# A change to a kernel

A Trainium2 kernel in Tile. Each change is traced through the code before it is run; then its result is given, and at the end why.

## The inputs

From the reference program:

~~~python
D_MODEL = 1024
BATCH = 1
SEQ = 512
DEPTH = 1
GRID_W = 64
NA_HEADS = 16
NA_HEAD_DIM = 64
ATTN_W = NA_HEADS * NA_HEAD_DIM
WIN_R = 8
WIN_C = 16
SSD_EXPAND = 2
D_INNER = SSD_EXPAND * D_MODEL
SSD_HEAD_DIM = 64
SSD_HEADS = D_INNER // SSD_HEAD_DIM
SSD_GROUPS = 8
HEADS_PER_GROUP = SSD_HEADS // SSD_GROUPS
D_STATE = 128
CONV_K = 5
CHUNK = 128
CONV_CH = D_INNER + 2 * SSD_GROUPS * D_STATE
NORM_GROUP = D_INNER // SSD_GROUPS
D_FF = 4 * D_MODEL
N_BRANCH = 2
N_IN = 3 * ATTN_W + D_INNER + CONV_CH + 2 * SSD_HEADS + N_BRANCH * D_MODEL
DN_ALPHA = (2 * DEPTH) ** 0.25
DN_BETA = (8 * DEPTH) ** -0.25
LN_EPS = 1e-5
RMS_EPS = 1e-5
kernel_name = "hybrid_natten_ssd_deepnorm_encoder"
~~~

The reference program's inputs, by name, type and shape:

~~~text
x: float32 [1, 512, 1024]
ln0_g: float32 [1024]
ln0_b: float32 [1024]
w_in: float32 [1, 1024, 11328]
conv_w: float32 [1, 5, 4096]
conv_b: float32 [1, 4096]
a_log: float32 [1, 2, 32]
dt_bias: float32 [1, 2, 32]
d_skip: float32 [1, 32]
ssd_norm_w: float32 [1, 2048]
rpb: float32 [1, 16, 15, 31]
w_attn_br: float32 [1, 1024, 1024]
w_ssd_br: float32 [1, 2048, 1024]
b_gate: float32 [1, 2048]
w_o: float32 [1, 1024, 1024]
ln1_g: float32 [1, 1024]
ln1_b: float32 [1, 1024]
w_ff1: float32 [1, 1024, 4096]
w_ff2: float32 [1, 4096, 1024]
ln2_g: float32 [1, 1024]
ln2_b: float32 [1, 1024]
~~~

## The kernel

This version passes the check below. Parts that the changes do not touch are left out, as marked.

~~~python
from contextlib import ExitStack
import numpy as np
import concourse.bass as bass
import concourse.tile as tile
from concourse import mybir
from concourse._compat import with_exitstack
F32 = mybir.dt.float32
F32R = mybir.dt.float32r
I32 = mybir.dt.int32
AF = mybir.ActivationFunctionType
ALU = mybir.AluOpType
PSUM = bass.MemoryType.PSUM
DRAM = bass.MemoryType.DRAM
P = 128
S = 512
D = 1024
NT = S // P
KD = D // P
D_INNER = 2048
D_FF = 4096
NH = 16
HD = 64
GW = 64
G = 8
HPG = 4
SH = 32
CT = 32
OFF_Q, OFF_K, OFF_V, OFF_Z = 0, 1024, 2048, 3072
OFF_X, OFF_B, OFF_C, OFF_DT, OFF_G = 5120, 7168, 8192, 9216, 9280
ALPHA = 2.0 ** 0.25
EPS = 1e-5
RPB_W = 48
BANKS = {"mm": 2, "tr": 2, "cb": 1, "yd": 1, "so": 2}
PC_CW = 0
PC_CB = PC_CW + CT * 5
PC_BG = PC_CB + CT
PC_NW = PC_BG + 16
# ... lines 38 to 41 left out
PC_N = PC_B1 + KD
CC_ID = 0
CC_TF = 128
CC_TB = 256
CC_MI = 384
CC_M0 = 640
CC_N = 896
@with_exitstack
def encoder_layer(ctx, tc, x, w_in, w_attn_br, w_ssd_br, w_o, w_ff1, w_ff2, pcols, rows64,
                  d_skip, ln_rows, rpb_pad, consts, lmask, out, dbg=None):
    nc = tc.nc
    def dump(name, ap):
        if dbg is not None and name in dbg:
            nc.sync.dma_start(dbg[name], ap)
    cp = ctx.enter_context(tc.tile_pool(name="cp", bufs=1))
    wp = ctx.enter_context(tc.tile_pool(name="wp", bufs=2))
    dp = ctx.enter_context(tc.tile_pool(name="dp", bufs=1, space=DRAM))
    psx = ctx.enter_context(tc.tile_pool(name="psx", bufs=1, space=PSUM))
    def split_weights(parts, nk, ncol, name, hi, lo, eng=nc.vector, pool=None, after=None):
        st = (pool or wp).tile([P, nk, ncol], F32, tag="ws", name=f"ws_{name}")
        c = 0
        for src, r0, c0, n in parts:
# ... lines 64 to 75 left out
    def weights(parts, nk, ncol, name, eng=nc.vector, pool=None, after=None):
        hi = (pool or wp).tile([P, nk, ncol], F32R, tag="wh", name=f"wh_{name}")
        lo = (pool or wp).tile([P, nk, ncol], F32R, tag="wl", name=f"wl_{name}")
        return split_weights(parts, nk, ncol, name, hi, lo, eng, pool, after)
    def mm3(o, lh, ll, rh, rl, start, stop):
        nc.tensor.matmul(o, lh, rh, start=start, stop=False)
        nc.tensor.matmul(o, ll, rh, start=False, stop=False)
        nc.tensor.matmul(o, lh, rl, start=False, stop=stop)
    def rsqrt(pool, v, n, name, keep=None):
        vh = pool.tile([P, n], F32, tag="rs_v", bufs=2, name=f"rs_v_{name}")
        nc.vector.tensor_scalar(out=vh, in0=v, scalar1=EPS, scalar2=None, op0=ALU.add)
        vn = pool.tile([P, n], F32, tag="rs_n", bufs=2, name=f"rs_n_{name}")
        nc.vector.tensor_scalar(out=vn, in0=vh, scalar1=-0.5, scalar2=None, op0=ALU.mult)
        y = pool.tile([P, n], F32, tag="rs_y", bufs=2, name=f"rs_y_{name}") if keep is None else keep
        nc.vector.tensor_scalar(out=y.bitcast(I32), in0=vh.bitcast(I32), scalar1=-0.5,
                                scalar2=float(0x5F3759DF), op0=ALU.mult, op1=ALU.add)
        t = pool.tile([P, n], F32, tag="rs_t", bufs=2, name=f"rs_t_{name}")
        for _ in range(3):
# ... lines 94 to 102 left out
    def layer_norm_core(pool, src, dst, name, keep=None):
        st = pool.tile([P, 2, 6], F32, tag="ln_st", bufs=2, name=f"ln_st_{name}")
        for j in range(2):
            nc.vector.bn_stats(st[:, j, :], src[:, j * 512 : (j + 1) * 512])
        mv, y = keep or (pool.tile([P, 2], F32, tag="ln_mv", bufs=2, name=f"ln_mv_{name}"), None)
        nc.vector.bn_aggr(mv, st)
        r = rsqrt(pool, mv[:, 1:2], 1, name, y)
        nc.vector.tensor_scalar(out=dst, in0=src, scalar1=mv[:, 0:1], scalar2=r, op0=ALU.subtract,
                                op1=ALU.mult)
    hpool = tc.tile_pool(name="hT", bufs=1, reuse_waits="tile")
    xpool = hpool.__enter__()
    hTh = xpool.tile([P, KD, S], F32R, name="hTh")
    hTl = xpool.tile([P, KD, S], F32R, name="hTl")
    ysacc = xpool.tile([P, KD, S], F32, name="ysacc")
    gc = tc.tile_pool(name="gc", bufs=1, reuse_waits="tile")
    gcp = gc.__enter__()
    pa = tc.tile_pool(name="pa", bufs=1, reuse_waits="tile")
    pap = pa.__enter__()
    xts = []
    cst = cp.tile([P, CC_N], F32, name="cst")
    pc = cp.tile([P, PC_N], F32, name="pc")
    for t in range(NT):
        xt = pap.tile([P, D], F32, name=f"xt{t}")
# ... lines 126 to 133 left out
    ones = gcp.tile([P, P], F32, name="ones")
    nc.vector.memset(ones, 1.0)
    eps = cp.tile([P, 1], F32, name="eps")
    nc.vector.memset(eps, EPS)
    warm = cp.tile([P, 1], F32, name="warm")
    nc.scalar.activation(warm, eps, AF.Sqrt)
    def to_channels(xn, t0, nt, gcol, bcol, dsth, dstl, pool, name):
        for k in range(KD):
            tp = psx.tile([P, nt, P], F32, tag="tr", bufs=BANKS["tr"], name=f"tp_{name}_{k}")
            for t in range(nt):
                nc.tensor.transpose(tp[:, t, :], xn[t][:, k * P : (k + 1) * P], ident)
            v = pool.tile([P, nt * P], F32, tag="tc_v", bufs=2, name=f"tc_{name}_{k}")
            nc.scalar.activation(v, tp, AF.Identity, bias=pc[:, bcol + k : bcol + k + 1],
                                 scale=pc[:, gcol + k : gcol + k + 1])
            sl = slice(t0 * P, (t0 + nt) * P)
            nc.vector.tensor_copy(dsth[:, k, sl], v)
            nc.vector.tensor_tensor(out=dstl[:, k, sl], in0=v, in1=dsth[:, k, sl].bitcast(F32),
                                    op=ALU.subtract)
    last = {}
    def in_turn(f, *args, **kw):
        e = f.__self__
        with tc.issue_after(last[e]) if e in last else ExitStack():
            last[e] = f(*args, **kw).ins
    v_, a_ = nc.vector, nc.scalar
    sts = [pap.tile([P, 2, 6], F32, name=f"ln0_st{t}") for t in range(NT)]
    mv = cp.tile([P, NT, 2], F32, name="ln0_mv")
    rs = cp.tile([P, NT, 2], F32, name="ln0_rs")
    ln0 = [(mv[:, t, 0:1], rs[:, t, 0:1]) for t in range(NT)]
    xns = [pap.tile([P, D], F32, name=f"xn{t}") for t in range(NT)]
    dtps = psx.tile([P, S], F32, tag="cb", bufs=BANKS["cb"], name="ps_dt")
    wdt = weights([(w_in, 0, OFF_DT, 64)], KD, 64, "dt", nc.gpsimd, pap)
    banks = (("so", "so", "yd", "tr"), ("tr", "mm", "mm", "so"))
    for t2 in range(2):
        toks = (2 * t2, 2 * t2 + 1)
# ... lines 168 to 173 left out
        vh = pap.tile([P, 2], F32, name=f"ln0_v{t2}")
        in_turn(a_.activation, vh, mv[:, pr, 1], AF.Sqrt, bias=eps)
        nv = pap.tile([P, 2], F32, name=f"ln0_n{t2}")
        in_turn(v_.tensor_scalar, out=nv, in0=mv[:, pr, 1], scalar1=EPS, scalar2=-0.5, op0=ALU.add,
                op1=ALU.mult)
        y = rs[:, pr, 0]
        in_turn(v_.reciprocal, y, vh)
        in_turn(v_.tensor_tensor, out=vh, in0=y, in1=y, op=ALU.mult)
        in_turn(v_.tensor_tensor, out=vh, in0=vh, in1=nv, op=ALU.mult)
        in_turn(v_.scalar_tensor_tensor, out=y, in0=vh, scalar=1.5, in1=y, op0=ALU.add, op1=ALU.mult)
        in_turn(v_.scalar_tensor_tensor, out=rs[:, pr, 1], in0=mv[:, pr, 0], scalar=-1.0, in1=y,
                op0=ALU.mult, op1=ALU.mult)
        halves = (slice(0, 512), slice(512, D))
        for t in toks:
            for c in halves:
                if t % 2 == 0:
                    in_turn(v_.tensor_scalar, out=xns[t][:, c], in0=xts[t][:, c],
                            scalar1=mv[:, t, 0:1], scalar2=rs[:, t, 0:1], op0=ALU.subtract,
                            op1=ALU.mult)
                else:
                    in_turn(a_.activation, xns[t][:, c], xts[t][:, c], AF.Identity,
                            scale=rs[:, t, 0:1], bias=rs[:, t, 1:2])
        tps = [psx.tile([P, 2, 2, P], F32, tag=b, bufs=BANKS[b], name=f"tp_h0_{t2}_{i}")
               for i, b in enumerate(banks[t2])]
# ... lines 198 to 204 left out
        after = []
        for half, tpx in enumerate((tps0, tps)):
            sl = slice(half * 256, (half + 1) * 256)
            for k in range(KD):
                v = pap.tile([P, 2 * P], F32, tag="tc_v", bufs=6, name=f"tc_h0_{half}_{k}")
                ins = nc.scalar.activation(v, tpx[k // 2][:, k % 2], AF.Identity,
                                           bias=pc[:, PC_B0 + k : PC_B0 + k + 1],
                                           scale=pc[:, PC_G0 + k : PC_G0 + k + 1])
                if half and k in (0, 5):
                    after.append(ins.ins)
                eng = nc.gpsimd if k % 2 and half == 0 else nc.vector
                nc.vector.tensor_copy(hTh[:, k, sl], v)
                eng.tensor_tensor(out=hTl[:, k, sl], in0=v, in1=hTh[:, k, sl].bitcast(F32),
                                  op=ALU.subtract)
            for k in range(KD):
                mm3(dtps[:64, sl], wdt[0][:, k, :], wdt[1][:, k, :], hTh[:, k, sl], hTl[:, k, sl],
                    k == 0, k == KD - 1)
    dump("hTh", hTh.bitcast(F32))
    def project(ps, w, col, width=P):
        wh, wl = w
        for k in range(KD):
            mm3(ps, wh[:, k, col : col + width], wl[:, k, col : col + width], hTh[:, k, :],
                hTl[:, k, :], k == 0, k == KD - 1)
    def group_weights(g, after=None, eng=None):
        wb = weights([(w_in, 0, OFF_B + g * P, P), (w_in, 0, OFF_C + g * P, P)], KD, 256, f"bc{g}",
                     nc.gpsimd if eng is None else eng, after=after)
        wx = weights([(w_in, 0, OFF_X + g * 256, 256)], KD, 256, f"x{g}", nc.gpsimd)
        return wb, wx
    w0 = group_weights(0, after, (nc.gpsimd, nc.vector))
    nc.sync.dma_start(cst[:, P:CC_N], consts[:, P:CC_N])
    r64 = gcp.tile([P, 2, 64], F32, name="r64")
    nc.sync.dma_start(r64, rows64.partition_broadcast(P))
    msk = gcp.tile([P, HPG, P], I32, name="msk")
    nc.sync.dma_start(msk, lmask)
    dsk = gcp.tile([P, SH], F32, name="dsk")
    nc.sync.dma_start(dsk, d_skip.partition_broadcast(P))
    pa.__exit__(None, None, None)
    sm = tc.tile_pool(name="sm", bufs=1, side="right", reuse_waits="tile")
    smp = sm.__enter__()
    dtT = smp.tile([64, S], F32, tag="tT", name="dtT")
    nc.scalar.activation(dtT, dtps[:64], AF.Copy)
    tp = psx.tile([P, NT, 64], F32, tag="tr", bufs=BANKS["tr"], name="tp_dt")
    for c in range(NT):
        nc.tensor.transpose(tp[:, c, :], dtT[:, c * P : (c + 1) * P], ident[:64, :64])
    def s64(name):
        return smp.tile([P, NT, 64], F32, name=name)
    xb = s64("xb")
    nc.vector.tensor_tensor(out=xb, in0=tp, in1=r64[:, 0:1, :].to_broadcast([P, NT, 64]), op=ALU.add)
    ab = s64("ab")
    nc.scalar.activation(ab, xb, AF.Abs)
    ee = ab
    ins = nc.scalar.activation(ee, ab, AF.Exp, scale=-1.0)
    rr = s64("rr")
    nc.vector.tensor_scalar(out=rr, in0=ee, scalar1=2.0, scalar2=None, op0=ALU.add)
    nc.vector.reciprocal(rr, rr)
    ss = s64("ss")
# ... lines 261 to 266 left out
    for n in (15, 13, 11, 9, 7, 5, 3):
        nc.vector.scalar_tensor_tensor(out=pp.rearrange(f2), in0=pp.rearrange(f2), scalar=1.0 / n,
                                       in1=uu.rearrange(f2), op0=ALU.add, op1=ALU.mult)
    nc.vector.tensor_scalar(out=ss, in0=ss, scalar1=2.0, scalar2=None, op0=ALU.mult)
    nc.vector.scalar_tensor_tensor(out=pp.rearrange(f2), in0=pp.rearrange(f2), scalar=1.0,
                                   in1=ss.rearrange(f2), op0=ALU.add, op1=ALU.mult)
    dt = gcp.tile([P, NT, 64], F32, name="dt")
    nc.vector.scalar_tensor_tensor(out=dt.rearrange(f2), in0=xb.rearrange(f2), scalar=0.0,
                                   in1=pp.rearrange(f2), op0=ALU.max, op1=ALU.add)
    ea = smp.tile([P, 64], F32, name="ea")
    with tc.issue_after(ins.ins):
        nc.scalar.activation(ea, r64[:, 1, :], AF.Exp)
    nc.vector.tensor_scalar(out=ea, in0=ea, scalar1=-1.0, scalar2=None, op0=ALU.mult)
# ... lines 280 to 286 left out
    er = ab
    nc.scalar.activation(er, ln, AF.Exp, scale=-1.0)
    nc.vector.tensor_tensor(out=er, in0=er, in1=dl, op=ALU.mult)
    nc.vector.scalar_tensor_tensor(out=ln.rearrange(f2), in0=er.rearrange(f2), scalar=-1.0,
                                   in1=ln.rearrange(f2), op0=ALU.add, op1=ALU.add)
    pcs = psx.tile([P, 2, NT, 64], F32, tag="cb", bufs=BANKS["cb"], name="pcs")
    acs_ps = pcs[:, 0, :, :]
# ... lines 294 to 297 left out
    acsT = smp.tile([64, S], F32, tag="tT", name="acsT")
    for d, tri in ((0, tri_f), (1, tri_b)):
        pt = psx.tile([P, S], F32, tag="so", bufs=BANKS["so"], name=f"ps_acsT{d}")
# ... lines 301 to 304 left out
    acs_d = dp.tile([G, NT, 2, HPG, P], F32, name="acs_d")
# ... lines 306 to 308 left out
    amd = gcp.tile([P, NT, 64], F32, name="amd")
    nc.vector.tensor_tensor(out=amd, in0=acs_ps, in1=ln, op=ALU.subtract)
    eacs = gcp.tile([P, NT, 64], F32, name="eacs")
    nc.scalar.activation(eacs, acs_ps, AF.Exp)
    dec = gcp.tile([P, NT, 64], F32, name="dec")
    nc.scalar.activation(dec, tot_ps, AF.Exp)
    wst = gcp.tile([P, NT, 64], F32, name="wst")
    nc.vector.tensor_tensor(out=wst, in0=tot_ps, in1=amd, op=ALU.subtract)
    nc.scalar.activation(wst, wst, AF.Exp)
    sb = tc.tile_pool(name="sb", bufs=1, reuse_waits="tile")
    sbp = sb.__enter__()
    dump("dt", dt)
    dump("eacs", eacs)
    def by_dir(t, c, g):
        return t[:, c, :].rearrange("p (d h) -> p d h", d=2)[:, :, g * HPG : (g + 1) * HPG]
    def conv(ps, ct, name):
        acc = sbp.tile([P, S], F32, tag="cv", bufs=6, name=f"cv_{name}")
        def tap(j):
            return pc[:, PC_CW + ct * 5 + j : PC_CW + ct * 5 + j + 1]
        nc.scalar.activation(acc, ps, AF.Identity, bias=pc[:, PC_CB + ct : PC_CB + ct + 1],
                             scale=tap(2))
        for j in (0, 1, 3, 4):
            d = j - 2
            o = slice(max(0, -d), S - max(0, d))
            i = slice(max(0, d), S - max(0, -d))
            nc.vector.scalar_tensor_tensor(out=acc[:, o], in0=ps[:, i], scalar=tap(j),
                                           in1=acc[:, o], op0=ALU.mult, op1=ALU.add)
        nc.scalar.activation(acc, acc, AF.Silu)
        return acc
    def ssd_project(g, wb, wx):
        res = []
        for i, (w, col, ct) in enumerate(((wb, 0, 16 + g), (wb, P, 24 + g), (wx, 0, 2 * g),
                                          (wx, P, 2 * g + 1))):
            ps = psx.tile([P, S], F32, tag="mm", bufs=BANKS["mm"], name=f"ps_x{g}_{i}")
            project(ps, w, col)
            res.append(conv(ps, ct, f"{g}_{i}"))
        return res
    def z_project(g):
        wz = weights([(w_in, 0, OFF_Z + g * 256, 256)], KD, 256, f"z{g}", nc.gpsimd)
        sz = sbp.tile([P, NT, 256], F32, tag="sz", name=f"sz{g}")
        for c2 in range(2):
            ps = psx.tile([P, 2, 256], F32, tag="mm", bufs=BANKS["mm"], name=f"ps_z{g}_{c2}")
            for j in range(2):
                c = 2 * c2 + j
                for k in range(KD):
                    mm3(ps[:, j, :], hTh[:, k, c * P : (c + 1) * P], hTl[:, k, c * P : (c + 1) * P],
                        wz[0][:, k, :], wz[1][:, k, :], k == 0, k == KD - 1)
            nc.scalar.activation(sz[:, 2 * c2 : 2 * c2 + 2, :], ps, AF.Silu)
        return sz
    def ssd(g, bT, cT, x0, x1):
        xT = (x0, x1)
        tp = psx.tile([P, NT, P], F32, tag="tr", bufs=BANKS["tr"], name=f"tp_b{g}")
        for c in range(NT):
            nc.tensor.transpose(tp[:, c, :], bT[:, c * P : (c + 1) * P], ident)
        btok = sbp.tile([P, NT, P], F32, tag="btok", name=f"btok{g}")
        nc.scalar.activation(btok, tp, AF.Copy)
        xtok = sbp.tile([P, NT, 256], F32, tag="xtok", name=f"xtok{g}")
        for c2 in range(2):
            tp = psx.tile([P, 2, 256], F32, tag="tr", bufs=BANKS["tr"], name=f"tp_x{g}_{c2}")
            for j in range(2):
                for i in range(2):
                    c = 2 * c2 + j
                    nc.tensor.transpose(tp[:, j, i * P : (i + 1) * P],
                                        xT[i][:, c * P : (c + 1) * P], ident)
            nc.scalar.activation(xtok[:, 2 * c2 : 2 * c2 + 2, :], tp, AF.Copy)
        cb = psx.tile([P, NT, P], F32, tag="cb", bufs=BANKS["cb"], name=f"cb{g}")
        for c in range(NT):
            sl = slice(c * P, (c + 1) * P)
            nc.tensor.matmul(cb[:, c, :], bT[:, sl], cT[:, sl], start=True, stop=True)
        cbd = sbp.tile([P, NT], F32, tag="cbd", name=f"cbd{g}")
        junk = sbp.tile([P, P], F32, tag="junk", name=f"junk{g}")
        for c in range(NT):
            nc.vector.tensor_tensor_reduce(out=junk, in0=cb[:, c, :], in1=ident, scale=1.0, scalar=0.0,
                                           op0=ALU.mult, op1=ALU.add, accum_out=cbd[:, c : c + 1])
        coef = sbp.tile([P, NT, HPG], F32, tag="coef", name=f"coef{g}")
        nc.vector.tensor_tensor(out=coef, in0=dt[:, :, 32 + g * HPG : 32 + (g + 1) * HPG],
                                in1=cbd.unsqueeze(2).to_broadcast([P, NT, HPG]), op=ALU.mult)
        nc.vector.tensor_tensor(
            out=coef, in0=coef,
            in1=dsk[:, g * HPG : (g + 1) * HPG].unsqueeze(1).to_broadcast([P, NT, HPG]), op=ALU.add)
        hst = sbp.tile([P, NT, 2, 256], F32, tag="hst", name=f"hst{g}")
        hst8 = hst.rearrange("p c d f -> p (c d) f")
        def of_pairs(t, a, step):
            v = t.rearrange("p c (d h) -> p (c d) h", d=2)[:, :, g * HPG : (g + 1) * HPG]
            return v[:, two(a, step)].unsqueeze(3).to_broadcast([P, 2, HPG, HD])
        def two(a, step):
            e = a + 2 * step
            return slice(a, e if e >= 0 else None, step)
        def weighted(c, ds):
            xw = sbp.tile([P, 2, 256], F32, tag="xw", bufs=2, name=f"xw{g}_{c}")
            x4 = xtok[:, c, :].rearrange("p (h q) -> p h q", h=HPG)
            if len(ds) == 2:
                nc.gpsimd.tensor_tensor(
                    out=xw.rearrange("p d (h q) -> p d h q", h=HPG),
                    in0=x4.unsqueeze(1).to_broadcast([P, 2, HPG, HD]), in1=of_pairs(wst, 2 * c, 1),
                    op=ALU.mult)
            else:
                d = ds[0]
                nc.gpsimd.tensor_tensor(
                    out=xw[:, d, :].rearrange("p (h q) -> p h q", h=HPG), in0=x4,
                    in1=by_dir(wst, c, g)[:, d, :].unsqueeze(2).to_broadcast([P, HPG, HD]),
                    op=ALU.mult)
            return xw
        st = psx.tile([P, 2, 256], F32, tag="so", bufs=BANKS["so"], name=f"st{g}_03")
        for d, c in ((0, 0), (1, 3)):
            xw = weighted(c, (d,))
            nc.tensor.matmul(st[:, d, :], btok[:, c, :], xw[:, d, :], start=True, stop=True)
        nc.scalar.activation(hst8[:, two(2, 3), :], st, AF.Copy)
        xws = {1: weighted(1, (0, 1)), 2: weighted(2, (0, 1))}
        for step, (src, dst) in enumerate((((2, 3), (4, -1)), ((4, -1), (6, -5)))):
            st = psx.tile([P, 2, 256], F32, tag="so", bufs=BANKS["so"], name=f"st{g}_{step}")
            for d in range(2):
                c = (1 + step) if d == 0 else (2 - step)
                nc.tensor.matmul(st[:, d, :], btok[:, c, :], xws[c][:, d, :], start=True, stop=True)
            tmp = sbp.tile([P, 2, 256], F32, tag="htmp", name=f"htmp{g}_{step}")
            nc.gpsimd.tensor_tensor(
                out=tmp.rearrange("p d (h q) -> p d h q", h=HPG),
                in0=hst8[:, two(*src), :].rearrange("p d (h q) -> p d h q", h=HPG),
                in1=of_pairs(dec, *src), op=ALU.mult)
            nc.vector.tensor_tensor(out=hst8[:, two(*dst), :], in0=st, in1=tmp, op=ALU.add)
        y = sbp.tile([P, NT, 256], F32, tag="yz", name=f"yz{g}")
        for c2 in range(2):
            cs = slice(2 * c2, 2 * c2 + 2)
            yd = psx.tile([P, 2, 256], F32, tag="yd", bufs=BANKS["yd"], name=f"yd{g}_{c2}")
            for c in (2 * c2, 2 * c2 + 1):
                bc = sbp.tile([P, 2, HPG, P], F32, tag="bc", bufs=4, name=f"bc{g}_{c}")
                nc.sync.dma_start(bc, acs_d[g, c].partition_broadcast(P))
                for d, eng in ((0, nc.vector), (1, nc.gpsimd)):
                    eng.tensor_tensor(
                        out=bc[:, d], in0=bc[:, d],
                        in1=by_dir(amd, c, g)[:, d, :].unsqueeze(2).to_broadcast([P, HPG, P]),
                        op=ALU.subtract)
                nc.vector.copy_predicated(bc[:, 0], msk, bc[:, 1])
                m = bc[:, 1]
                nc.scalar.activation(m, bc[:, 0], AF.Exp)
                nc.vector.tensor_tensor(out=m, in0=m,
                                        in1=cb[:, c : c + 1, :].to_broadcast([P, HPG, P]),
                                        op=ALU.mult)
                for h in range(HPG):
                    nc.tensor.matmul(yd[:, c % 2, h * HD : (h + 1) * HD], m[:, h, :],
                                     xtok[:, c, h * HD : (h + 1) * HD], start=True, stop=True)
            t2 = sbp.tile([P, 2, 256], F32, tag="t2", bufs=2, name=f"t2_{g}_{c2}")
            nc.gpsimd.tensor_tensor(
                out=t2.rearrange("p c (h q) -> p c h q", h=HPG),
                in0=xtok[:, cs, :].rearrange("p c (h q) -> p c h q", h=HPG),
                in1=coef[:, cs, :].unsqueeze(3).to_broadcast([P, 2, HPG, HD]), op=ALU.mult)
            for c in (2 * c2, 2 * c2 + 1):
                ds = [d for d in range(2) if (c, d) not in ((0, 0), (3, 1))]
                yo = psx.tile([P, 2, 256], F32, tag="so", bufs=BANKS["so"], name=f"yo{g}_{c}")
                d0, d1 = ds[0], ds[-1] + 1
                mm = nc.tensor.matmul(yo[:, d0:d1, :], cT[:, c * P : (c + 1) * P], hst[:, c, d0:d1, :],
                                      start=True, stop=True)
                t1 = sbp.tile([P, 2, 256], F32, tag="t1", bufs=2, name=f"t1_{g}_{c}")
                t14, yo4 = (t[:, d0:d1].rearrange("p d (h q) -> p d h q", h=HPG) for t in (t1, yo))
                if len(ds) == 2:
                    ea4 = of_pairs(eacs, 2 * c, 1)
                else:
                    ea4 = by_dir(eacs, c, g)[:, d0:d1, :].unsqueeze(3).to_broadcast(
                        [P, 1, HPG, HD])
                nc.vector.tensor_tensor(out=t14, in0=yo4, in1=ea4, op=ALU.mult)
                for d in ds:
                    nc.gpsimd.tensor_tensor(out=t2[:, c % 2], in0=t2[:, c % 2], in1=t1[:, d],
                                            op=ALU.add)
            for c in (2 * c2, 2 * c2 + 1):
                nc.vector.tensor_tensor(out=y[:, c, :], in0=yd[:, c % 2], in1=t2[:, c % 2],
                                        op=ALU.add)
        return y, mm.ins
    def gated_norm(g, yz, sz):
        ssq = sbp.tile([P, NT], F32, tag="ssq", name=f"ssq{g}")
        for c in range(NT):
            if c % 2 == 0:
                cs = slice(c, c + 2)
                nc.gpsimd.tensor_tensor(out=yz[:, cs], in0=yz[:, cs], in1=sz[:, cs], op=ALU.mult)
            nc.scalar.activation(sz[:, c, :], yz[:, c, :], AF.Square, accum_out=ssq[:, c : c + 1])
        nc.vector.tensor_scalar(out=ssq, in0=ssq, scalar1=1.0 / 256.0, scalar2=None, op0=ALU.mult)
        r = rsqrt(sbp, ssq, NT, f"rms{g}")
        for c in range(NT):
            nc.vector.tensor_scalar(out=yz[:, c, :], in0=yz[:, c, :], scalar1=r[:, c : c + 1],
                                    scalar2=None, op0=ALU.mult)
        dump(f"yn{g}", yz)
        yTh = sbp.tile([P, 2, S], F32R, tag="yTh", name=f"yTh{g}")
        yTl = sbp.tile([P, 2, S], F32R, tag="yTl", name=f"yTl{g}")
        for i in range(2):
            tp = psx.tile([P, NT, P], F32, tag="tr", bufs=BANKS["tr"], name=f"tp_y{g}_{i}")
            for c in range(NT):
                nc.tensor.transpose(tp[:, c, :], yz[:, c, i * P : (i + 1) * P], ident)
            nw = pc[:, PC_NW + 2 * g + i : PC_NW + 2 * g + i + 1]
            nc.scalar.activation(yTh[:, i, :], tp, AF.Copy, scale=nw)
            nc.vector.scalar_tensor_tensor(out=yTl[:, i, :], in0=tp.rearrange("p c s -> p (c s)"),
                                           scalar=nw, in1=yTh[:, i, :].bitcast(F32), op0=ALU.mult,
                                           op1=ALU.subtract)
        return yTh, yTl
    def ssd_branch(g, yh, yl):
        e = nc.vector if g >= G - 2 else nc.gpsimd
        wh, wl = weights([(w_ssd_br, g * 256, 0, D)], 2, D, f"sbr{g}", e)
        for d in range(KD):
            ps = psx.tile([P, S], F32, tag="mm", bufs=BANKS["mm"], name=f"ps_sbr{g}_{d}")
            for k in range(2):
                mm3(ps, wh[:, k, d * P : (d + 1) * P], wl[:, k, d * P : (d + 1) * P], yh[:, k, :],
                    yl[:, k, :], k == 0, k == 1)
            if g == 0:
                nc.scalar.activation(ysacc[:, d, :], ps, AF.Copy)
            else:
                nc.vector.tensor_tensor(out=ysacc[:, d, :], in0=ps, in1=ysacc[:, d, :], op=ALU.add)
    def merge_gates(d2, br):
        wg = weights([(w_in, 0, OFF_G + br * D + d2 * 256, 256)], KD, 256, f"g{d2}_{br}")
        gt = gep.tile([P, 2, S], F32, tag="gt", bufs=4, name=f"gt{d2}_{br}")
        for j in range(2):
            d = 2 * d2 + j
            ps = psx.tile([P, S], F32, tag="mm", bufs=BANKS["mm"], name=f"ps_g{d}_{br}")
            project(ps, wg, j * P)
            nc.scalar.activation(gt[:, j, :], ps, AF.Sigmoid,
                                 bias=pc[:, PC_BG + br * KD + d : PC_BG + br * KD + d + 1])
        return gt
    nxt = ssd_project(0, *w0)
    for g in range(G):
        y, last_mm = ssd(g, *nxt)
        done = ys if g else None
        ys = gated_norm(g, y, z_project(g))
        if g + 1 < G:
            nxt = ssd_project(g + 1, *group_weights(g + 1))
        if g == 0:
            sm.__exit__(None, None, None)
            ge = tc.tile_pool(name="ge", bufs=1, side="right", reuse_waits="tile")
            gep = ge.__enter__()
            gates = [[merge_gates(0, br) for br in range(2)]]
        if g == G - 1:
            with tc.issue_after(last_mm):
                ssd_branch(g - 1, *done)
        if g != G - 2:
            ssd_branch(g, *ys)
    sb.__exit__(None, None, None)
    gc.__exit__(None, None, None)
    dump("ysacc", ysacc)
    apool = tc.tile_pool(name="ap", bufs=1, reuse_waits="tile")
    app = apool.__enter__()
    aT = app.tile([P, KD, S], F32, tag="aT", name="aT")
    vpool = tc.tile_pool(name="vp", bufs=1, reuse_waits="tile")
    vpp = vpool.__enter__()
    vhl = vpp.tile([P, 4, NH // 2, 4, HD], F32R, name="vhl")
    hb = tc.tile_pool(name="hb", bufs=1, reuse_waits="tile")
    hbp = hb.__enter__()
    hBh = hbp.tile([P, KD, S], F32R, name="hBh")
    hBl = hbp.tile([P, KD, S], F32R, name="hBl")
# ... lines 553 to 557 left out
    for s in range(4):
        wv = weights([(w_in, 0, OFF_V + s * 256, 256)], KD, 256, f"v{s}")
        for b2 in range(2):
            ps = psx.tile([P, 2, 256], F32, tag="mm", bufs=BANKS["mm"], name=f"ps_v{s}_{b2}")
            for j in range(2):
                bs = slice((2 * b2 + j) * P, (2 * b2 + j + 1) * P)
                for k in range(KD):
                    mm3(ps[:, j, :], hBh[:, k, bs], hBl[:, k, bs],
                        wv[0][:, k, :], wv[1][:, k, :], k == 0, k == KD - 1)
            for j in range(2):
                b, prs = 2 * b2 + j, slice(2 * s, 2 * s + 2)
                pv4 = ps[:, j, :].rearrange("p (r h q) -> p r h q", r=2, h=2)
                hi = vhl[:, b, prs, 0:4:3, :]
                nc.scalar.activation(hi, pv4, AF.Copy)
                nc.vector.tensor_tensor(out=vhl[:, b, prs, 1:3, :], in0=pv4, in1=hi.bitcast(F32),
                                        op=ALU.subtract)
    hb.__exit__(None, None, None)
    at = tc.tile_pool(name="at", bufs=1, reuse_waits="tile")
    atp = at.__enter__()
    def q_views(src, dst):
        s3 = src.rearrange("p (r c) -> p r c", r=8)[:, ::-1, :]
        s4 = s3[:, :, 8:56].rearrange("p r (m i) -> p m r i", m=3)
        return ([(s4[:, m, :, ::-1], dst[:, m + 1]) for m in range(3)]
                + [(s3[:, :, 56:64][:, :, ::-1], dst[:, 0, :, 8:16]),
                   (s3[:, :, 0:8][:, :, ::-1], dst[:, 0, :, 0:8])])
    for pr in range(NH // 2):
        wqk = weights([(w_in, 0, OFF_Q + pr * P, P), (w_in, 0, OFF_K + pr * P, P)], KD, 256, f"qk{pr}")
        psq = psx.tile([P, S], F32, tag="mm", bufs=BANKS["mm"], name=f"ps_q{pr}")
        project(psq, wqk, 0)
        qf = atp.tile([P, S], F32, tag="qf", name=f"qf{pr}")
        nc.scalar.activation(qf, psq, AF.Copy, scale=0.125)
        qs = atp.tile([P, 2, 4, 8, 16], F32R, tag="qs", name=f"qs{pr}")
        halves = (slice(0, HD), slice(HD, P))
        for hh, hp in enumerate(halves):
            for sv, dv in q_views(qf[hp], qs[hp, hh]):
                nc.scalar.activation(dv, sv, AF.Copy)
            for (sv, dv), (_, hv) in zip(q_views(qf[hp], qs[halves[1 - hh], hh]),
                                         q_views(qf[hp], qs[hp, hh])):
                nc.gpsimd.tensor_tensor(out=dv, in0=sv, in1=hv.bitcast(F32), op=ALU.subtract)
        psk = psx.tile([P, S], F32, tag="mm", bufs=BANKS["mm"], name=f"ps_k{pr}")
        project(psk, wqk, P)
        kf = atp.tile([P, S], F32, tag="kf", name=f"kf{pr}")
        nc.scalar.activation(kf, psk, AF.Copy)
        kh = atp.tile([P, 2, S], F32R, tag="kh", name=f"kh{pr}")
        kl = atp.tile([P, S], F32R, tag="kl", name=f"kl{pr}")
        for hh, hp in enumerate(halves):
            nc.vector.tensor_copy(kh[hp, hh], kf[hp])
            nc.vector.tensor_copy(kh[halves[1 - hh], hh], kf[hp])
            nc.gpsimd.tensor_tensor(out=kl[hp], in0=kf[hp], in1=kh[hp, hh].bitcast(F32),
                                    op=ALU.subtract)
        kl_g = kl.rearrange("p (r b j) -> p b r j", r=8, b=4)
        for hh in range(2):
# ... lines 610 to 612 left out
            raw = atp.tile([P, 8, 32], F32, tag="raw", bufs=2, name=f"raw{h}")
            base = rpb_pad[h]
            for rr_ in range(8):
                nc.sync.dma_start(
                    raw[rr_ * 16 : (rr_ + 1) * 16],
                    bass.AP(base.tensor, base.offset + rr_ * RPB_W, [[1, 16], [RPB_W, 8], [1, 32]]))
            bias = atp.tile([P, 2, 2, 8, 16], F32, tag="bias", name=f"bias{h}")
            for half in range(2):
                nc.gpsimd.tensor_tensor(
                    out=bias[:, 0, half], in0=raw[:, :, half * 16 : half * 16 + 16],
                    in1=cst[:, CC_MI + half * P : CC_MI + (half + 1) * P].rearrange(
                        "p (r j) -> p r j", r=8), op=ALU.add)
                nc.gpsimd.tensor_tensor(
                    out=bias[:, 1, half], in0=raw[:, :, (1 - half) * 16 : (1 - half) * 16 + 16],
                    in1=cst[:, CC_M0 + half * P : CC_M0 + (half + 1) * P].rearrange(
                        "p (r j) -> p r j", r=8), op=ALU.add)
            sc = atp.tile([P, 4, 256], F32, tag="sc", bufs=2, name=f"sc{h}")
            mx = atp.tile([P, 4], F32, tag="mx", bufs=2, name=f"mx{h}")
            sums = atp.tile([P, 4], F32, tag="sums", bufs=2, name=f"sums{h}")
            for m2 in range(2):
                pss = psx.tile([P, 2, 256], F32, tag="so", bufs=BANKS["so"], name=f"pss{h}_{m2}")
                for j in range(2):
                    m = 2 * m2 + j
                    bsl = slice(m - 1, m + 1) if m else slice(0, 4, 3)
                    nc.tensor.matmul(pss[:, j, :], qs[:, hh, m], kh_g[:, bsl], start=True, stop=False)
                    nc.tensor.matmul(pss[:, j, :], qs[hp, hh, m], kl_g[hp, bsl], start=False,
                                     stop=True)
                for j in range(2):
                    m = 2 * m2 + j
                    nc.vector.tensor_tensor_reduce(
                        out=sc[:, m, :], in0=pss[:, j, :],
                        in1=bias[:, 1 if m == 0 else 0].rearrange("p a r j -> p (a r j)"), scale=1.0,
                        scalar=-3.0e38, op0=ALU.add, op1=ALU.max, accum_out=mx[:, m : m + 1])
            nc.vector.tensor_scalar(out=mx, in0=mx, scalar1=-1.0, scalar2=None, op0=ALU.mult)
            for m in range(4):
                nc.scalar.activation(sc[:, m, :], sc[:, m, :], AF.Exp, bias=mx[:, m : m + 1],
                                     accum_out=sums[:, m : m + 1])
            nc.vector.reciprocal(sums, sums)
# ... lines 651 to 654 left out
            for b2 in range(2):
                tp = psx.tile([P, 2, 2, P], F32, tag="tr", bufs=BANKS["tr"], name=f"tp_p{h}_{b2}")
                for j in range(2):
                    b = 2 * b2 + j
                    for which in range(2):
                        m = (b + which) % 4
                        half = (0 if b == 0 else 1) if m == 0 else 1 - which
                        nc.tensor.transpose(tp[:, j, which, :],
                                            sc[:, m, half * P : (half + 1) * P], ident)
                pth = atp.tile([P, 2, 2, P], F32R, tag="pth", bufs=3, name=f"pth{h}_{b2}")
                ptl = atp.tile([P, 2, 2, P], F32R, tag="ptl", bufs=3, name=f"ptl{h}_{b2}")
                nc.scalar.activation(pth, tp, AF.Copy)
                nc.vector.tensor_tensor(out=ptl, in0=tp, in1=pth.bitcast(F32), op=ALU.subtract)
                pts.append((pth, ptl))
            po = psx.tile([P, 4, P], F32, tag="yd", bufs=BANKS["yd"], name=f"po{h}")
            def pv(b, w0, nw, m0, start, stop):
                th, tl = (t[:, b % 2, w0 : w0 + nw, :] for t in pts[b // 2])
                v = vhl[:, b, pr, 2 * hh : 2 * hh + 2, :]
                nc.tensor.matmul(po[:, m0 : m0 + nw, :], v, th, start=start, stop=False)
                nc.tensor.matmul(po[:, m0 : m0 + nw, :], v, tl, start=False, stop=stop)
# ... lines 675 to 679 left out
            low = atp.tile([P, 4, P], F32, tag="low", name=f"low{h}")
            nc.scalar.activation(low[hp], po[HD - hh * HD : P - hh * HD], AF.Copy)
            pov, lov = (t[hp].rearrange("p m (r i) -> p m r i", r=8) for t in (po, low))
            for (dv, sv), (_, lv) in zip(q_views(aT[hp, pr, :], pov), q_views(aT[hp, pr, :], lov)):
                nc.vector.tensor_tensor(out=dv, in0=sv, in1=lv, op=ALU.add)
    gates.append([merge_gates(1, 0), merge_gates(1, 1)])
    at.__exit__(None, None, None)
    vpool.__exit__(None, None, None)
    dump("aT", aT)
    agp = tc.tile_pool(name="ag", bufs=1, reuse_waits="tile")
    ag = agp.__enter__()
    aTh = ag.tile([P, KD, S], F32R, name="aTh")
    aTl = ag.tile([P, KD, S], F32R, name="aTl")
    for k in range(KD):
        ins = nc.scalar.activation(aTh[:, k], aT[:, k], AF.Copy)
        nc.vector.tensor_tensor(out=aTl[:, k], in0=aT[:, k], in1=aTh[:, k].bitcast(F32),
                                op=ALU.subtract)
    ya = app.tile([P, KD, S], F32, tag="aT", name="ya")
    for d2 in range(4):
        wa = weights([(w_attn_br, 0, d2 * 256, 256)], KD, 256, f"abr{d2}",
                     nc.vector if d2 else nc.gpsimd,
                     after=(ins.ins, ins.ins) if d2 == 1 else None)
        for j in range(2):
            d = 2 * d2 + j
            ps = psx.tile([P, S], F32, tag="mm", bufs=BANKS["mm"], name=f"ps_abr{d}")
            for k in range(KD):
                mm3(ps, wa[0][:, k, j * P : (j + 1) * P], wa[1][:, k, j * P : (j + 1) * P],
                    aTh[:, k, :], aTl[:, k, :], k == 0, k == KD - 1)
            nc.scalar.activation(ya[:, d, :], ps, AF.Copy)
    agp.__exit__(None, None, None)
    rx0 = tc.tile_pool(name="rx0", bufs=1, side="right", reuse_waits="tile")
    rx0p = rx0.__enter__()
    rows0 = rx0p.tile([P, 2, D], F32, name="rows0")
    def first_norm(t, xt, eng):
        nc.sync.dma_start(xt, x[t * P : (t + 1) * P, :])
        mean, rstd = ln0[t]
        eng.tensor_scalar(out=xt, in0=xt, scalar1=mean, scalar2=rstd, op0=ALU.subtract,
                                op1=ALU.mult)
        eng.tensor_tensor(out=xt, in0=xt, in1=rows0[:, 0, :], op=ALU.mult)
        eng.tensor_tensor(out=xt, in0=xt, in1=rows0[:, 1, :], op=ALU.add)
        return xt
    gp = tc.tile_pool(name="gp", bufs=1, side="right", reuse_waits="tile")
    gpp = gp.__enter__()
    mgh = gpp.tile([P, KD, S], F32R, name="mgh")
    mgl = gpp.tile([P, KD, S], F32R, name="mgl")
    for d2 in range(4):
# ... lines 726 to 740 left out
        if d2 == 2:
            h0 = {t: first_norm(t, rx0p.tile([P, D], F32, name=f"xr{t}"), nc.vector)
                  for t in range(2)}
    def row(i):
        r = gep.tile([P, D], F32, tag="gt", bufs=4, name=f"row{i}")
        nc.sync.dma_start(r, ln_rows[i].partition_broadcast(P))
        return r
# ... lines 748 to 751 left out
    fp = ctx.enter_context(tc.tile_pool(name="fp", bufs=1, reuse_waits="tile"))
    h1Th = fp.tile([P, KD, S], F32R, tag="h1Th", name="h1Th")
    h1Tl = fp.tile([P, KD, S], F32R, tag="h1Tl", name="h1Tl")
    acc = [fp.tile([P, D], F32, name=f"acc{t}") for t in range(NT)]
    h0.update({t: first_norm(t, acc[t], nc.gpsimd) for t in (2, 3)})
    ep = tc.tile_pool(name="ep", bufs=1, reuse_waits="tile")
    epp = ep.__enter__()
    def ff1_half(w1, j, ps, half):
        c = slice(half * 256, (half + 1) * 256)
        for k in range(KD):
            mm3(ps[:, c], w1[0][:, k, j * P : (j + 1) * P], w1[1][:, k, j * P : (j + 1) * P],
                h1Th[:, k, c], h1Tl[:, k, c], k == 0, k == KD - 1)
    for t2 in range(2):
        toks = (2 * t2, 2 * t2 + 1)
        for s in range(4):
# ... lines 767 to 769 left out
            pss = {t: psx.tile([P, 256], F32, tag=tag, bufs=BANKS[tag], name=f"ps_o{t}_{s}")
# ... lines 771 to 779 left out
        if t2:
            early = []
            for s in range(2):
                w1 = weights([(w_ff1, 0, s * 256, 256)], KD, 256, f"f1_0_{s}")
                for j in range(2):
                    tag = ("so", "yd", "cb", "so")[2 * s + j]
                    ps = psx.tile([P, S], F32, tag=tag, bufs=BANKS[tag], name=f"ps_f1_0_{2 * s + j}")
# ... lines 787 to 798 left out
    ffp = ctx.enter_context(tc.tile_pool(name="ffp", bufs=1, reuse_waits="tile"))
    NQ = D_FF // D
    for fq in range(NQ):
        last = fq == NQ - 1
        gh = ffp.tile([P, KD, S], F32R, tag="gh", bufs=2, name=f"gh{fq}")
        gl = ffp.tile([P, KD, S], F32R, tag="gl", bufs=2, name=f"gl{fq}")
        for s in range(4):
            if fq or s > 1:
                w1 = weights([(w_ff1, 0, fq * D + s * 256, 256)], KD, 256, f"f1_{fq}_{s}")
            for j in range(2):
# ... lines 809 to 812 left out
                else:
                    ps = psx.tile([P, S], F32, tag="mm", bufs=BANKS["mm"], name=f"ps_f1_{fq}_{f}")
# ... lines 815 to 817 left out
                rl = ffp.tile([P, S], F32, tag="rl", bufs=2, name=f"rl{fq}_{f}")
# ... lines 819 to 821 left out
                nc.vector.tensor_tensor(out=gl[:, f, :], in0=rl, in1=gh[:, f, :].bitcast(F32),
                                        op=ALU.subtract)
        def ff2(ps, t, wh, wl):
            ts_ = slice(t * P, (t + 1) * P)
            for k in range(KD):
                mm3(ps, gh[:, k, ts_], gl[:, k, ts_], wh[:, k, :], wl[:, k, :], k == 0, k == KD - 1)
        if not last:
            for s in range(4):
                w2 = weights([(w_ff2, fq * D, s * 256, 256)], KD, 256, f"f2_{fq}_{s}")
                cs = slice(s * 256, (s + 1) * 256)
                for t in range(NT):
                    ps = psx.tile([P, 256], F32, tag="mm", bufs=BANKS["mm"], name=f"ps_f2_{fq}_{s}_{t}")
# ... lines 834 to 842 left out
    w2h = ffp.tile([P, KD, 512], F32R, tag="gh", bufs=2, name="w2h")
    w2l = ffp.tile([P, KD, 512], F32R, tag="gl", bufs=2, name="w2l")
# ... lines 845 to 850 left out
    for t in range(NT):
        st = ffp.tile([P, 3, 6], F32, tag="ln2_st", bufs=2, name=f"ln2_st{t}")
        for i, (c0, n, wh, wl) in enumerate(slabs):
            ps = psx.tile([P, n], F32, tag="mm", bufs=BANKS["mm"], name=f"ps_f2_3_{t}_{i}")
# ... lines 855 to 858 left out
        mv = ffp.tile([P, 2], F32, tag="ln2_mv", bufs=2, name=f"ln2_mv{t}")
# ... lines 860 to 885 left out
def lay_out(inp):
    def cols(v, n):
        return v.reshape(n, P).T
    a = {k: np.asarray(v) for k, v in inp.items()}
# ... lines 890 to 907 left out
def kernel(**inputs):
    import concourse.bacc as bacc
    from concourse.bass_utils import run_bass_kernel_spmd
    nc = bacc.Bacc("TRN2", target_bir_lowering=False, num_devices=1)
    arrays = {f"in_{k}": v for k, v in lay_out(inputs).items()}
    args = [nc.dram_tensor(k, v.shape, mybir.dt.from_np(v.dtype), kind="ExternalInput").ap()
            for k, v in arrays.items()]
    args.append(nc.dram_tensor("out_0", (S, D), F32, kind="ExternalOutput").ap())
    with tile.TileContext(nc, schedule_with_timeline_sim=True) as tc:
        encoder_layer(tc, *args)
    r = run_bass_kernel_spmd(nc, [arrays], core_ids=[0])
    return r.results[0]["out_0"].reshape(1, S, D)
~~~

## The check

Each version is built for the chip and then run in the instruction-level simulator with its race detector on. The run must end, and the outputs must be finite and agree with the reference within bounds. A version can fail by a data race, a semaphore race, a deadlock, NaN or inf, wrong values, a read of memory that it has not written, or a refusal by the build. The simulator fills memory that was never written with NaN and refuses most reads of bytes that still belong to an earlier tile. Tile gives a tile its slot at its first write; tiles of one tag take their slots in the order in which the code first writes them, while other ready work may be reordered; a deadlock over slots is found when the kernel is built.

## Change 1, to the kernel above

~~~diff
--- before.py
+++ after.py
@@ -322,16 +322,19 @@
     def by_dir(t, c, g):
         return t[:, c, :].rearrange("p (d h) -> p d h", d=2)[:, :, g * HPG : (g + 1) * HPG]
     def conv(ps, ct, name):
+        raw = sbp.tile([P, S], F32, tag="cvr", bufs=3, name=f"cvr_{name}")
         acc = sbp.tile([P, S], F32, tag="cv", bufs=6, name=f"cv_{name}")
         def tap(j):
             return pc[:, PC_CW + ct * 5 + j : PC_CW + ct * 5 + j + 1]
-        nc.scalar.activation(acc, ps, AF.Identity, bias=pc[:, PC_CB + ct : PC_CB + ct + 1],
-                             scale=tap(2))
+        nc.scalar.activation(raw, ps, AF.Copy)
+        nc.vector.tensor_scalar(out=acc, in0=raw, scalar1=tap(2),
+                                scalar2=pc[:, PC_CB + ct : PC_CB + ct + 1], op0=ALU.mult,
+                                op1=ALU.add)
         for j in (0, 1, 3, 4):
             d = j - 2
             o = slice(max(0, -d), S - max(0, d))
             i = slice(max(0, d), S - max(0, -d))
-            nc.vector.scalar_tensor_tensor(out=acc[:, o], in0=ps[:, i], scalar=tap(j),
+            nc.vector.scalar_tensor_tensor(out=acc[:, o], in0=raw[:, i], scalar=tap(j),
                                            in1=acc[:, o], op0=ALU.mult, op1=ALU.add)
         nc.scalar.activation(acc, acc, AF.Silu)
         return acc
@@ -431,7 +434,7 @@
             cs = slice(2 * c2, 2 * c2 + 2)
             yd = psx.tile([P, 2, 256], F32, tag="yd", bufs=BANKS["yd"], name=f"yd{g}_{c2}")
             for c in (2 * c2, 2 * c2 + 1):
-                bc = sbp.tile([P, 2, HPG, P], F32, tag="bc", bufs=4, name=f"bc{g}_{c}")
+                bc = sbp.tile([P, 2, HPG, P], F32, tag="bc", bufs=3, name=f"bc{g}_{c}")
                 nc.sync.dma_start(bc, acs_d[g, c].partition_broadcast(P))
                 for d, eng in ((0, nc.vector), (1, nc.gpsimd)):
                     eng.tensor_tensor(
@@ -486,8 +489,8 @@
             nc.vector.tensor_scalar(out=yz[:, c, :], in0=yz[:, c, :], scalar1=r[:, c : c + 1],
                                     scalar2=None, op0=ALU.mult)
         dump(f"yn{g}", yz)
-        yTh = sbp.tile([P, 2, S], F32R, tag="yTh", name=f"yTh{g}")
-        yTl = sbp.tile([P, 2, S], F32R, tag="yTl", name=f"yTl{g}")
+        yTh = sbp.tile([P, 2, S], F32R, tag=f"yTh{g % 2}", name=f"yTh{g}")
+        yTl = sbp.tile([P, 2, S], F32R, tag=f"yTl{g % 2}", name=f"yTl{g}")
         for i in range(2):
             tp = psx.tile([P, NT, P], F32, tag="tr", bufs=BANKS["tr"], name=f"tp_y{g}_{i}")
             for c in range(NT):
@@ -498,18 +501,22 @@
                                            scalar=nw, in1=yTh[:, i, :].bitcast(F32), op0=ALU.mult,
                                            op1=ALU.subtract)
         return yTh, yTl
-    def ssd_branch(g, yh, yl):
-        e = nc.vector if g >= G - 2 else nc.gpsimd
-        wh, wl = weights([(w_ssd_br, g * 256, 0, D)], 2, D, f"sbr{g}", e)
-        for d in range(KD):
-            ps = psx.tile([P, S], F32, tag="mm", bufs=BANKS["mm"], name=f"ps_sbr{g}_{d}")
-            for k in range(2):
-                mm3(ps, wh[:, k, d * P : (d + 1) * P], wl[:, k, d * P : (d + 1) * P], yh[:, k, :],
-                    yl[:, k, :], k == 0, k == 1)
-            if g == 0:
-                nc.scalar.activation(ysacc[:, d, :], ps, AF.Copy)
-            else:
-                nc.vector.tensor_tensor(out=ysacc[:, d, :], in0=ps, in1=ysacc[:, d, :], op=ALU.add)
+    def ssd_branch(g2, parts):
+        e = nc.vector if g2 == G // 2 - 1 else nc.gpsimd
+        for s in range(2):
+            wh, wl = weights([(w_ssd_br, g2 * 512, s * 512, 512)], 4, 512, f"sbr{g2}_{s}", e)
+            for j in range(4):
+                d = 4 * s + j
+                ps = psx.tile([P, S], F32, tag="mm", bufs=BANKS["mm"], name=f"ps_sbr{g2}_{d}")
+                for k in range(4):
+                    yh, yl = parts[k // 2]
+                    mm3(ps, wh[:, k, j * P : (j + 1) * P], wl[:, k, j * P : (j + 1) * P],
+                        yh[:, k % 2, :], yl[:, k % 2, :], k == 0, k == 3)
+                if g2 == 0:
+                    nc.scalar.activation(ysacc[:, d, :], ps, AF.Copy)
+                else:
+                    nc.vector.tensor_tensor(out=ysacc[:, d, :], in0=ps, in1=ysacc[:, d, :],
+                                            op=ALU.add)
     def merge_gates(d2, br):
         wg = weights([(w_in, 0, OFF_G + br * D + d2 * 256, 256)], KD, 256, f"g{d2}_{br}")
         gt = gep.tile([P, 2, S], F32, tag="gt", bufs=4, name=f"gt{d2}_{br}")
@@ -521,10 +528,13 @@
                                  bias=pc[:, PC_BG + br * KD + d : PC_BG + br * KD + d + 1])
         return gt
     nxt = ssd_project(0, *w0)
+    ys = {}
     for g in range(G):
         y, last_mm = ssd(g, *nxt)
-        done = ys if g else None
-        ys = gated_norm(g, y, z_project(g))
+        if g == G - 1:
+            with tc.issue_after(last_mm):
+                ssd_branch(G // 2 - 2, (ys[G - 4], ys[G - 3]))
+        ys[g] = gated_norm(g, y, z_project(g))
         if g + 1 < G:
             nxt = ssd_project(g + 1, *group_weights(g + 1))
         if g == 0:
@@ -532,11 +542,8 @@
             ge = tc.tile_pool(name="ge", bufs=1, side="right", reuse_waits="tile")
             gep = ge.__enter__()
             gates = [[merge_gates(0, br) for br in range(2)]]
-        if g == G - 1:
-            with tc.issue_after(last_mm):
-                ssd_branch(g - 1, *done)
-        if g != G - 2:
-            ssd_branch(g, *ys)
+        if g % 2 and g != G - 3:
+            ssd_branch(g // 2, (ys[g - 1], ys[g]))
     sb.__exit__(None, None, None)
     gc.__exit__(None, None, None)
     dump("ysacc", ysacc)
~~~

### Trace

1. The diff, hunk by hunk.
- `conv`: new tile `raw`, tag `cvr`, 3 slots of [P, 512] F32. ScalarE copies `ps` (PSUM tag `mm`) into it. VectorE forms `acc` from `raw` with two [P,1] scalars, and the four shifted taps read `raw`.
- `ssd`: tag `bc` goes from 4 slots to 3.
- `gated_norm`: tags `yTh`/`yTl` become `yTh0`/`yTh1` and `yTl0`/`yTl1`, one slot each.
- `ssd_branch`: takes a pair index and two parts, loads weights as [P, 4, 512], and accumulates over k = 0..3.
- Main loop: `ys` becomes a dict. Branch 2 is written at g = 7, before `gated_norm(7)` and under `issue_after(last_mm)`. The other pairs are written at odd g except 5.

2. `conv`. The old form was `scale * ps + bias`. The new one is `raw * tap(2) + pc[PC_CB + ct]` with `op0=ALU.mult, op1=ALU.add`, the same value. Both scalars are F32 [P,1] columns of `pc`, so their dtypes agree. For j = 0: d = -2, o = 2..512, i = 0..510; `raw` was written over all 512 columns first. For j = 4: o = 0..510, i = 2..512. Every read of `raw` is covered by the one Copy. The two SBUF inputs both start at partition 0, so the quadrant hazard does not arise.

3. Can `cvr` with 3 slots stall? Four convs run per group, so the fourth `raw` needs the first released. Its last reader is the j = 4 tap of the first conv, which needs only `raw` and `acc`. The `cv` tag has 6 slots and four new accumulators per group, as before. This closes on those taps, which wait on nothing later.

4. `bc` with 3 slots. Trips are c = 0, 1, 2, 3, so c = 3 reuses the slot of c = 0. The last readers of that slot are the four `yd` matmuls through `m = bc[:, 1]`. They write `yd{g}_0` in its own bank and need `xtok`, both available by then, so the slot comes free.

5. Weights. `ws`, `wh` and `wl` were [P, 2, 1024] and are now [P, 4, 512]: 8192 bytes either way. Rows `g2 * 512` plus 4 × 128 cover groups 2·g2 and 2·g2+1. k = 0, 1 take `parts[0]` and k = 2, 3 take `parts[1]`, with `k % 2` choosing the half. d = 4s + j runs 0..7, and columns `s * 512 + j * 128` equal d·128. One `mm3` chain starts at k = 0 and stops at k = 3 over one 2 KiB bank. `g2 == 0` writes `ysacc` before any add. The values are right.

6. Space once `ge` is open, in bytes per partition.
- `cp`: cst 3584, pc 1024 (if lines 38 to 41 hold the four 8-column norm sets), four small tiles padded to 128; 4736.
- `wp`: 6 × 8192 = 49152. `hT`: 3 × 16384 = 49152.
- `gc`: 512 + 512 + 2048 + 128 + 5 × 1024 = 8320.
- `sb`: cv 12288, cvr 6144, sz 4096, btok 2048, xtok 4096, cbd 32, junk 512, coef 64, hst 8192, xw 4096, htmp 2048, yz 4096, bc 12288, t2 4096, t1 4096, ssq 32, rs 256, yT 16384; 84864.
- `ge`: 4 × 4096 = 16384.

The sum is 212608. Trainium skill's SBUF page gives about 208 KiB usable, or about 212,800 bytes, so about 200 bytes remain. Some lines of `gc` and `rsqrt` are left out, so the printed lines show a fit but a narrow one.

7. Which pair is written when?
- g = 1: `1 % 2` and 1 != 5, branch 0 with ys[0], ys[1].
- g = 3: branch 1 with ys[2], ys[3].
- g = 5: `g != G - 3` is false, so nothing.
- g = 7: branch `G // 2 - 2` = 2 with ys[4], ys[5], after `ssd(7)`; then branch 3 with ys[6], ys[7].

All names exist and each pair appears once.

8. How long do ys[4] and ys[5] hold their slots? `yTh4` is in tag `yTh0`, one slot. `gated_norm(6)` writes `yTh6`, also tag `yTh0`, during g = 6. The last readers of `yTh4` are branch 2's matmuls, written at g = 7. A tile's release depends on all of its accessors, so the first write of `yTh6` waits for branch 2. That alone is only a delay. Can branch 2 run without `yTh6`?

9. What branch 2 waits for. `with tc.issue_after(last_mm): ssd_branch(G // 2 - 2, ...)` places its PE instructions behind `last_mm` of `ssd(7)`, the final `yo7_3` matmul. That matmul reads `hst[:, 3, ...]`, which comes from the `st7` matmuls reading `btok7`. `btok7` is copied from `tp_b7`, a PSUM tile of tag `tr`.

10. What `tp_b7` waits for. `BANKS["tr"]` is 2. In code order the `tr` tiles around here are `tp_y6_0` and `tp_y6_1` (`gated_norm(6)`), then `tp_b7`. At g = 6 `merge_gates` does not run, and its tiles and those of `ssd_project(7)` use `mm` in any case. `tp_b7` needs the slot of `tp_y6_0`, whose readers are `nc.scalar.activation(yTh[:, i, :], tp, AF.Copy, scale=nw)` and the `yTl` subtraction that follows it. That activation is the first write of `yTh6` and has no slot. `tp_y6_1` is held likewise, its copy writing the same `yTh6`.

11. The cycle: `yTh6` write → release of `yTh4` → branch 2 matmuls → `last_mm` of `ssd(7)` → `hst7` → `btok7` → `tp_b7` → release of a `tr` slot → `yTh6` write. Could reordering break it? Tiles of one tag are first written in code order, so `tp_b7` cannot take a `tr` slot ahead of `tp_y6_0`. `yTh6` has a single slot under its tag. The `issue_after` edge is fixed. No schedule escapes.

12. Does the old placement have the same shape? There `yTh7` waited for branch 6, which waited for `last_mm` of `ssd(7)`. `ssd(7)` used `tr` tiles that come before `tp_y7_0`, so nothing came back round. In the new code the blocked norm belongs to g = 6, ahead of `ssd(7)`, and that turns the delay into a cycle.

13. The other pairs. `yTh2` waits for branch 0, written at g = 1 with no edge to a later `ssd`; it needs only its weights, `mm` banks and ys[0], ys[1]. `yTh4` waits for branch 1 at g = 3, likewise. `yTh7` waits for branch 2, again with no edge of its own that leads back. Only g = 6 closes a ring.

14. Weighing. The values, operands and `conv` reads hold, and the space sum fits narrowly on printed lines. The slot ring through `yTh0`, `tr` and `issue_after(last_mm)` is certain on every schedule, and waiting on a slot rather than overwriting it rules out a stale read. The forecast is a deadlock over slots, found when the kernel is built.

Verdict before the run: it deadlocks (chance of passing: 4 in 100).

### Result

The version deadlocked.

~~~text
DeadlockException: Deadlock detected!
Tile bc7_3_4134 (needed by I-4135, InstDMACopy from kernel.py::438) is waiting for a slot of tag 'bc' of pool 'sb' (bufs=3); all of that tag's slots are held by bc7_0_4085, bc7_1_4096, bc7_2_4123.
Tile yTh6_3855 (needed by I-3862, InstActivation from kernel.py::499) is waiting for a slot of tag 'yTh0' of pool 'sb' (bufs=1); all of that tag's slots are held by yTh4_2971.
Tile tp_b7_4024 (needed by I-4025, InstMatmult from kernel.py::365) is waiting for a slot of tag 'tr' of pool 'psx' (bufs=2); all of that tag's slots are held by tp_y6_0_3857, tp_y6_1_3864.
Tile wh_z7_4288 (needed by I-4292, InstActivation from kernel.py::72) is waiting for a slot of tag 'wh' of pool 'wp' (bufs=2); all of that tag's slots are held by wh_sbr2_0_4160, wh_sbr2_1_4224.
Tile ws_sbr3_1_4507 (needed by I-4508, InstDMACopy from kernel.py::64) is waiting for a slot of tag 'ws' of pool 'wp' (bufs=2); all of that tag's slots are held by ws_sbr3_0_4443, ws_z7_4290.
If the tiles on a line above must be live at the same time, raise bufs= for their tag or give some of them another tag.
  line 923, in kernel: with tile.TileContext(nc, schedule_with_timeline_sim=True) as tc:
~~~

## Trying a fix

Step 11 found this ring: yTh6 waits for yTh4, tp_b7 for tp_y6_0 and tp_y6_1. The bc, wh and ws lines follow from it. Branch 2 must stand behind ssd(6), before gated_norm(6); that keeps pairing, deferral and the edge.

~~~diff
--- before.py
+++ after.py
@@ -532,5 +532,5 @@
     for g in range(G):
         y, last_mm = ssd(g, *nxt)
-        if g == G - 1:
+        if g == G - 2:
             with tc.issue_after(last_mm):
                 ssd_branch(G // 2 - 2, (ys[G - 4], ys[G - 3]))
~~~

Branch 2 now stands behind the last matmul of ssd(6), whose tr tiles precede tp_y6_0, so freeing yTh4 needs nothing from gated_norm(6). ys[4] and ys[5] exist, and the sums into ysacc keep their order. yTh7 waits for the same branch, without a ring. Slot counts and space are unchanged. The narrow margin, unprinted lines and a fault hidden by the deadlock remain risks, though smaller than the gain. Chance of passing: 88 in 100.

The patched version passed the check.

The run confirms the placement behind `ssd(6)`: the check passes, though the patched version was not run on a chip. The patch cures the fault. It gives up branch 2 as work deferred behind `ssd(7)`. Keeping the branch at g = 7 and dropping its `issue_after` edge would take that link out of the ring, but is untested. A second slot for `yTh0` and `yTl0` would take 8192 bytes, where step 6 leaves about 200.

## Why change 1 failed

The deciding rule is Tile's: a tile gets its slot at its first write, and only after every accessor of the tile that holds it, its readers included. The code's `issue_after` edge adds an order that those readers must keep. The kernel before the change also deferred a branch behind `ssd(7)`, but the norm tile that this held back was `yTh7`, whose norm comes after the `tr` tiles of `ssd(7)`.

On a chip. The build stops while the instructions are being ordered, so no program exists and nothing reaches a chip.

The trace in hindsight. The forecast was right, by the right cause, which steps 8 to 11 trace. Step 4 is false where it says "both available by then, so the slot comes free": in group 7 `xtok7` never arrives, since its transposes come after `tp_b7` in the `tr` order, and so `bc7_3` finds no slot. That wait follows from the ring, and the patched version passes with `bufs=3`. Step 6 recounts to 212608 bytes but rests on left-out lines of `pc`, `gc` and `rsqrt`; the patched version keeps the same tiles and fits. It also keeps the arithmetic of steps 2 and 5, whose values the check accepts, while the order of step 7 has changed for branch 2 alone.

To carry over. When a consumer is deferred behind a later instruction with `issue_after`, list the tiles it keeps alive, and check whether any tile waiting for their slots comes before that instruction and holds back something it needs, such as the release of a PSUM slot.
